# A change to a kernel

A Trainium2 kernel in raw Bass. Each change is traced through the code before it is run; then its result is given, and at the end why.

## The inputs

From the reference program:

~~~python
D_MODEL = 1024
BATCH = 1
SEQ = 256
DEPTH = 1
N_MIXERS = 4
CHUNK = 64
CONV_K = 5
PLE_DIM = 256
GDN_QK_HEADS = 8
GDN_V_HEADS = 16
GDN_HEAD_DIM = 128
GDN_KEY_WIDTH = GDN_QK_HEADS * GDN_HEAD_DIM
GDN_VAL_WIDTH = GDN_V_HEADS * GDN_HEAD_DIM
GDN_CONV_CH = 2 * GDN_KEY_WIDTH + GDN_VAL_WIDTH
GDN_IN = GDN_CONV_CH + GDN_VAL_WIDTH + 4 * GDN_V_HEADS
M2_D_INNER = 2 * D_MODEL
M2_HEAD_DIM = 64
M2_HEADS = M2_D_INNER // M2_HEAD_DIM
M2_GROUPS = 4
M2_HEADS_PER_GROUP = M2_HEADS // M2_GROUPS
M2_STATE = 128
M2_CONV_CH = M2_D_INNER + 2 * M2_GROUPS * M2_STATE
M2_IN = M2_D_INNER + M2_CONV_CH + 2 * M2_HEADS
HG_EXPAND = 128
HG_HEADS = D_MODEL // HG_EXPAND
HG_WIDTH = HG_HEADS * HG_EXPAND
HG_IN = 5 * HG_WIDTH
GLA_HEADS = 4
GLA_KEY_WIDTH = D_MODEL // 2
GLA_VAL_WIDTH = D_MODEL
GLA_K = GLA_KEY_WIDTH // GLA_HEADS
GLA_V = GLA_VAL_WIDTH // GLA_HEADS
GLA_GATE_RANK = 16
GLA_GATE_TEMP = 16.0
GLA_IN = 2 * GLA_KEY_WIDTH + 2 * GLA_VAL_WIDTH + 2 * GLA_GATE_RANK
def setup_inputs(seed=0):
    out = dict(first_inputs(seed))
    for name, value in second_inputs(seed + 1).items():
        if name != "x":
            out[name + "_2"] = value
    return out
def setup_inputs(seed=0):
    import zlib
    import numpy as np
    out = dict(_drawn_inputs(seed))
    spreads = {}
    factors = {'gdn_norm_w': 2.805,
     'moe_b_group': 8.0,
     'moe_b_router': 4.663,
     'e_norm_2': 2.729,
     'e_g_head_2': 4.725,
     'e_s_pool_2': 5.519,
     'o_norm_2': 3.845,
     'o_g_kv_2': 8.0,
     'o_g_q_2': 8.0,
     'o_g_k_2': 8.0}
    for name, (base, spread) in spreads.items():
        noise = np.random.default_rng([zlib.crc32(name.encode()), seed]).standard_normal(out[name].shape)
        drawn = base * np.exp(spread * noise) if base else spread * noise
        out[name] = jnp.asarray(drawn.astype(out[name].dtype))
    for name, factor in factors.items():
        out[name] = (out[name] * factor).astype(out[name].dtype)
    return out
~~~

## The kernel

This version passes the check below. Parts that the changes do not touch are left out, as marked.

~~~python
import numpy as np
import concourse.bass as bass
from concourse import mybir
F32 = mybir.dt.float32
ALU = mybir.AluOpType
ACT = mybir.ActivationFunctionType
AX, AXY = mybir.AxisListType.X, mybir.AxisListType.XY
P = 128
T = 256
NT = T // P
D = 1024
KT = D // P
UC = 256
QKH, VH, HD = 8, 16, 128
REP = VH // QKH
TAPS = 5
# ... lines 17 to 20 left out
CH, CD = 16, 64
IH, IDIM = 4, 64
CAP = 32
GRP = 4
# ... lines 25 to 28 left out
RING = (15, 14, 13, 12, 11, 10, 4, 5, 9, 8, 7, 6, 16, 17, 0, 1, 2, 3, 18, 19)
# ... lines 30 to 34 left out
NSLOT = 20
# ... lines 36 to 54 left out
        self.sem, self.base, self.step, self.n = sem, base, step, 0
    def up(self):
        self.n += self.step
        return self.sem, self.step
# ... lines 59 to 67 left out
    def of(self, engine, name, step=1):
# ... lines 69 to 79 left out
def constants():
# ... lines 81 to 83 left out
    half = P // 2
# ... lines 85 to 129 left out
class Build:
    def __init__(self, nc, ins, out):
# ... lines 132 to 136 left out
        self.ps = nc.alloc_psum_tensor("ps", [P, 8, 512], F32)
        self.slots = nc.alloc_sbuf_tensor("slots", [P, 6, KT, UC], F32)
# ... lines 139 to 141 left out
        self.bias_rows = nc.dram_tensor("bias_rows", (CH, 2 * T), F32, kind="Internal").ap()
        self.x = nc.alloc_sbuf_tensor("x", [P, NT, D], F32)
        self.xt = nc.alloc_sbuf_tensor("xt", [P, KT, T], F32)
# ... lines 145 to 166 left out
    def bank(self, b, n=512, at=0):
        return self.ps[:, b, at:at + n]
    def four(self, b):
        return self.bank(b).rearrange("p (n j) -> p n j", n=4)
    def two(self, b, n=512):
        return self.bank(b, n).rearrange("p (n t) -> p n t", n=2)
# ... lines 173 to 191 left out
        M, groups, done = self.nc.tensor, 4 // halves, []
# ... lines 193 to 208 left out
        M = self.nc.tensor
# ... lines 210 to 218 left out
    def turn_scalar(self, dst, ktiles, banks, turned, kept, scale=None):
        A, n = self.nc.scalar, len(banks)
# ... lines 221 to 230 left out
        al, g, new = self.alloc, Place(), self.signals.of
# ... lines 232 to 234 left out
        g.egc, g.neg = (al(n, [P, 2, 2, VH]) for n in ("egc", "neg"))
# ... lines 236 to 244 left out
        g.S, g.Sd = al("S", [P, 2, REP, P]), al("Sd", [P, 2, REP, P])
# ... lines 246 to 263 left out
        g.cn, g.vv = al("cn", [P, 4, T]), al("vv", [P, 2, T])
# ... lines 265 to 272 left out
        g.step = ((0, 0), (1, 0), (1, 1), (0, 1))
# ... lines 274 to 301 left out
        g.cleared2, g.masked, g.blank = (new("POOL", n) for n in ("w_cleared", "level_masked", "blank_made"))
# ... lines 303 to 309 left out
        SP, I = self.nc.sync, self.ins
# ... lines 311 to 369 left out
    def gdn_tensor(self, g):
        M, c, bank, ps = self.nc.tensor, self.c, self.bank, self.ps
        ident, hx, hq = c["ident"], g.halves, g.quarters
# ... lines 373 to 519 left out
        def turn_out(h):
            M.wait_ge(*g.o_scaled(h + 1))
            if h + 3 < QKH:
                M.wait_ge(*g.sums_kept(h + 4))
            else:
                M.wait_ge(*(g.v_kept(h + 2) if h + 2 <= QKH else self.y_made(2 * (QKH - 1))))
            for cc in range(2):
                for v in range(REP):
                    q = M.transpose(bank(2, P, (cc * 2 + v) * P), g.os[:, cc, v, :], ident)
            q.then_inc(*g.o_turned.up())
# ... lines 530 to 534 left out
        for half in range(2):
# ... lines 536 to 565 left out
        for part in range(2):
# ... lines 567 to 578 left out
        for part in range(2):
            project_half(1, 1, part)
        for part in range(2):
# ... lines 582 to 697 left out
        M, s, t = self.nc.tensor, OUT_SLOTS[0][cg], part // 2
# ... lines 699 to 710 left out
        M, s = self.nc.tensor, OUT_SLOTS[1][cg]
# ... lines 712 to 720 left out
    def gdn_scalar(self, g):
        A, bank, two, col, ps, hx = self.nc.scalar, self.bank, self.two, self.col, self.ps, g.halves
# ... lines 723 to 729 left out
        def unfold(row, b):
            src = bank(b, T).rearrange("p (c x i) -> p c x i", c=2, x=2)
# ... lines 732 to 763 left out
        def cross(h):
# ... lines 765 to 767 left out
            for x in range(2):
                for a in range(2):
                    p, w = g.quarters[2 * x + a], a ^ x
                    src = bank(4, 256).rearrange("p (c z i) -> p c z i", c=2, z=4)[p, :, 2 * w:2 * w + 2]
                    q = A.activation(g.W[h % 3][p, :, 2 * w:2 * w + 2, 32 * (1 - a):32 * (2 - a)], src, ACT.Copy,
                                     scale=-1.0)
# ... lines 774 to 778 left out
        def scale_keys(h, n):
# ... lines 780 to 784 left out
            for v in range(REP):
                q = A.activation(g.kk[h % 2][:, n, v, :], g.ktm[:, cc, :], ACT.Copy,
                                 scale=g.rates[:, h, cc, 2 + w, v:v + 1])
            q.then_inc(*g.kk_made.up())
        def decay_state(h, n):
            cc, w = g.step[n]
            A.wait_ge(*g.s_kept(3 * h + n))
            for x in range(2):
                for v in range(REP):
                    q = A.activation(g.Sd[:, w ^ x, v, :], g.S[:, w ^ x, v, :], ACT.Copy,
                                     scale=g.eg[:, x, cc, w ^ x, 2 * h + v:2 * h + v + 1])
            q.then_inc(*g.s_decayed.up())
        def silu(h):
            A.wait_ge(*g.qk_conv(2 * h + 2))
            if h > 2:
                A.wait_ge(*g.reads(3 * (h - 3) + 3))
            for cc in range(2):
                q = A.activation(g.cv[h % 3][:, :, cc * P:(cc + 1) * P].rearrange("p z (x i) -> p z x i", x=2),
                                 self.chunks(g.cn[:, 0:2], cc), ACT.Silu)
            q.then_inc(*g.qk_silu.up())
# ... lines 805 to 841 left out
        def keep_v(h):
            A.wait_ge(*g.v_turned(h + 1))
            A.wait_ge(*g.norms(h + 1))
            for cc in range(2):
                q = A.activation(g.vtm[h % 2][:, cc].rearrange("p v e -> p (v e)"), bank(2, 256, cc * 256), ACT.Copy,
                                 scale=g.invk[:, h, cc:cc + 1])
# ... lines 848 to 873 left out
        def keep_out(h):
            A.wait_ge(*g.o_turned(h + 1))
            src = bank(2).rearrange("p (c v x i) -> p c v x i", c=2, v=REP, x=2)
            y = self.yt[:, 2 * h:2 * h + 2, :]
            for cc in range(2):
                A.activation(self.chunks(y, cc), src[:, cc], ACT.Copy, scale=g.nw[:, 0:1]).then_inc(
                    *self.y_made.up())
# ... lines 881 to 967 left out
    def gdn_vector(self, g):
        V, bank, ps, hx, c = self.nc.vector, self.bank, self.ps, g.halves, self.c
# ... lines 970 to 983 left out
        def conv(h, pair, tap):
# ... lines 985 to 989 left out
            for s in (2 * pair, 2 * pair + 1):
                src, w = g.raw[:, s, tap:tap + T], g.cw[:, h, s * TAPS + tap:s * TAPS + tap + 1]
# ... lines 992 to 1077 left out
        def out(h, n):
            cc, w = g.step[n]
            V.wait_ge(*g.avs(4 * h + n + 1))
            o, src = g.o[h % 2][:, cc].rearrange("p v e -> p (v e)"), bank(7, 256, 256)
# ... lines 1082 to 1215 left out
        al, g, new = self.alloc, Place(), self.signals.of
# ... lines 1217 to 1221 left out
        g.lg = al("lg", [P, NT, NG])
# ... lines 1223 to 1231 left out
        g.pt, g.lnf = al("pt", [P, 2, T]), al("lnf", [P, 2, 2, KT])
# ... lines 1233 to 1243 left out
        g.half = lambda b: self.bank(b).rearrange("p (k s) -> p k s", k=KT // 2)
# ... lines 1245 to 1308 left out
        SP, I = self.nc.sync, self.ins
# ... lines 1310 to 1325 left out
        SP, I = self.nc.sync, self.ins
# ... lines 1327 to 1335 left out
    def moe_tensor(self, g):
        M, bank, c = self.nc.tensor, self.bank, self.c
        FT, NG = HID // P, GROUPS + EXPERTS
        def turn_raw(u):
            t, k0, n, b, added = g.raw_units[u]
# ... lines 1341 to 1346 left out
        def route(u):
            t, k0, n, b, added = g.raw_units[u]
# ... lines 1349 to 1392 left out
        M, bank = self.nc.tensor, self.bank
# ... lines 1394 to 1405 left out
    def hidden_tensor(self, g, i):
        M, bank, c, FT = self.nc.tensor, self.bank, self.c, HID // P
        for half in range(2):
            slots = self.step_slots(i, half)
# ... lines 1410 to 1438 left out
    def step_slots(self, i, j):
        slots = [RING[(12 * i + 4 * j + e) % NSLOT] for e in range(GRP)]
# ... lines 1441 to 1443 left out
    def down(self, g, i):
        M, FT = self.nc.tensor, HID // P
        slots = self.step_slots(i, 2)
# ... lines 1447 to 1463 left out
        M = self.nc.tensor
# ... lines 1465 to 1473 left out
    def moe_scalar(self, g):
        A = self.nc.scalar
        A.preload_act_table_set("natural_log_exp_and_others")
        def keep_raw(u):
            t, k0, n, b, added = g.raw_units[u]
# ... lines 1479 to 1481 left out
        def scale_rows(t):
            A.wait_ge(*g.nm_made(t + 1))
            A.wait_ge(*g.raw_turned(2 + 3 * t))
            A.activation(self.x[:, t], self.x[:, t], ACT.Identity, scale=g.stats[:, t, 25:26],
                         bias=g.nm[:, t:t + 1]).then_inc(*g.scaled.up())
# ... lines 1487 to 1499 left out
        for k in range(4):
            q = A.activation(g.xg[:, k], self.bank(0, P, k * P), ACT.Identity, scale=g.lnf[:, 0, 0, k:k + 1],
                             bias=g.lnf[:, 0, 1, k:k + 1])
        q.then_inc(*g.xg_a.up())
    def hidden_scalar(self, g, i):
        A = self.nc.scalar
# ... lines 1506 to 1519 left out
        A = self.nc.scalar
# ... lines 1521 to 1525 left out
        M = self.nc.tensor
# ... lines 1527 to 1532 left out
    def norm_scalar(self, g, row, t):
        A, var = self.nc.scalar, g.stats[:, t, 25:26]
        n = 2 * row + t + 1
        A.wait_ge(*g.var(n))
        A.activation(var, var, ACT.Ln, bias=self.col(1)).then_inc(*g.var_ln.up())
        A.wait_ge(*g.var_ln(n))
        A.activation(var, var, ACT.Exp, scale=-0.5).then_inc(*g.var_exp.up())
    def norm_kept_scalar(self, g, row, t, bank):
        A = self.nc.scalar
        A.wait_ge(*g.route_in(3))
        A.wait_ge(*g.turned(2 * t + 1))
        for k in range(4):
            q = A.activation(self.xt[:, k, t * P:(t + 1) * P], self.bank(bank, P, k * P), ACT.Identity,
                             scale=g.lnf[:, row, 0, k:k + 1], bias=g.lnf[:, row, 1, k:k + 1])
        q.then_inc(*g.xt_kept.up())
    def norm_kept_vector(self, g, row, t, bank):
        V = self.nc.vector
# ... lines 1550 to 1556 left out
        V, st = self.nc.vector, g.stats
# ... lines 1558 to 1563 left out
        V, st, x = self.nc.vector, g.stats, self.x[:, t]
# ... lines 1565 to 1567 left out
        V, x, w, b = self.nc.vector, self.x[:, t], g.rows[:, 0], g.rows[:, 1]
# ... lines 1569 to 1579 left out
    def moe_vector(self, g):
        V, c, bank, m = self.nc.vector, self.c, self.bank, g.m
        NG = GROUPS + EXPERTS
        def v(q):
            q.then_inc(*g.step.up())
            V.wait_ge(*g.step.last())
# ... lines 1586 to 1630 left out
        lg, g1, e1, e2, o1, o2 = g.lg, g.g1, g.e1, g.e2, g.o1, g.o2
# ... lines 1632 to 1686 left out
    def hidden_vector(self, g, i):
        V, bank = self.nc.vector, self.bank
# ... lines 1689 to 1698 left out
        V.wait_ge(*g.silu(i + 1))
# ... lines 1700 to 1702 left out
        if i + 1 < STEPS:
            V.wait_ge(*g.gathered(i + 2))
            V.tensor_copy(g.xg[:, 4:8], g.half(1)).then_inc(*g.xg_v.up())
    def high_out(self, g, i):
        V = self.nc.vector
# ... lines 1708 to 1722 left out
        M, FT, bank = self.nc.tensor, HID // P, self.bank
# ... lines 1724 to 1755 left out
    def spill_scalar(self, g):
        A, FT = self.nc.scalar, HID // P
        for j in range(KT // 2):
            A.wait_ge(*g.spill_x_turned(j + 1))
            A.activation(self.xt[:, 2 * j:2 * j + 2, :], self.two(j), ACT.Copy).then_inc(*g.spill_x_kept.up())
# ... lines 1761 to 1771 left out
        V = self.nc.vector
# ... lines 1773 to 1806 left out
    def moe_end_vector(self, g):
        V = self.nc.vector
        V.wait_ge(g.spill_over.sem, 1)
        def add(t):
            V.wait_ge(*(g.scattered(STEPS) if t else g.first_half(1)))
            x = self.x[:, t].rearrange("p (a n) -> p a n", a=2)
            V.scalar_tensor_tensor(x, x, ALPHA, self.ps[:, 4 + 2 * t:6 + 2 * t], ALU.mult, ALU.add).then_inc(
# ... lines 1814 to 1826 left out
        al, g, new = self.alloc, Place(), self.signals.of
# ... lines 1828 to 1844 left out
        M, n2 = self.nc.tensor, self.norm2
# ... lines 1846 to 1875 left out
        M = self.nc.tensor
# ... lines 1877 to 1882 left out
    def embed_scalar(self, g):
        A = self.nc.scalar
        def gate(cg):
            A.wait_ge(*g.projected[cg])
            A.activation(g.sg[:, cg], self.bank(4 + cg).rearrange("p (t n) -> p t n", t=NT), ACT.Sigmoid).then_inc(
                *g.gates.up())
# ... lines 1889 to 1912 left out
        V = self.nc.vector
# ... lines 1914 to 1924 left out
        al, g, new = self.alloc, Place(), self.signals.of
# ... lines 1926 to 1937 left out
        g.diag, g.rrow, g.gf = al("diag", [P, NT, P]), al("rrow", [P, T]), al("gf", [P, T])
# ... lines 1939 to 1967 left out
    def even_sync(self, g):
        SP, I = self.nc.sync, self.ins
# ... lines 1970 to 1972 left out
        SP.dma_start(self.slots[:, 4].rearrange("p a b -> p (a b)")[:, 0:n], I["c_pool"]).then_inc(
# ... lines 1974 to 1977 left out
        SP.dma_start(g.bif[:, :], I["e_b_if_2"].to_broadcast([P, 2 * AH])).then_inc(*g.loaded.up())
# ... lines 1979 to 1990 left out
    def even_tensor(self, g):
        M, c, bank = self.nc.tensor, self.c, self.bank
        g.qk_done = [self.first_unit]
        for i in range(2):
            for s in range(4):
                if (i, s) == (0, 0):
                    M.wait_ge(*g.diag_made(1))
# ... lines 1998 to 2000 left out
                    q.then_inc(*g.r_spread.up())
                    continue
                if i > 0:
                    M.wait_ge(*g.raw_made(s + 1))
# ... lines 2005 to 2024 left out
        M.wait_ge(*g.raw_made(8))
# ... lines 2026 to 2037 left out
        M.wait_ge(*g.silu(2))
# ... lines 2039 to 2069 left out
        def pool(i):
            b = i % 2
            if i >= 2:
                M.wait_ge(*g.p_kept(i - 1))
# ... lines 2074 to 2078 left out
        def mix(i):
            b = i % 2
            M.wait_ge(*g.p_kept(i + 1))
# ... lines 2082 to 2142 left out
        M = self.nc.tensor
# ... lines 2144 to 2150 left out
        M, done = self.nc.tensor, []
# ... lines 2152 to 2162 left out
    def even_scalar(self, g):
        A, bank = self.nc.scalar, self.bank
        r = self.rms[:, 8:8 + NT]
        A.wait_ge(*g.sums_made(1))
        A.activation(r, r, ACT.Ln, scale=1.0 / D, bias=self.col(0)).then_inc(*g.st_ln.up())
        A.wait_ge(*g.st_ln(1))
        A.activation(r, r, ACT.Exp, scale=-0.5).then_inc(*g.st_exp.up())
        A.wait_ge(*g.r_spread(1))
        A.activation(g.rrow[:, :], bank(5, T), ACT.Copy).then_inc(*g.rrow_kept.up())
        A.wait_ge(*g.gates_f(1))
        A.activation(g.gf[0:2 * AH, :], self.ps[0:2 * AH, 4, 0:T], ACT.Copy).then_inc(*g.gf_kept.up())
        A.wait_ge(*g.abs_made(1))
        A.activation(g.l2[:, :, :], g.l2[:, :, :], ACT.Exp, scale=-1.0).then_inc(*g.abs_exp.up())
        A.wait_ge(*g.abs_exp(1))
        A.activation(g.l2[:, :, :], g.l2[:, :, :], ACT.Ln, bias=1.0).then_inc(*g.soft_ln.up())
        for i in range(2):
            A.wait_ge(*g.convolved(8 * i + 8))
            o = g.qk[:, 8 * i:8 * i + 8, :]
            A.activation(o, o, ACT.Silu).then_inc(*g.silu.up())
        for cg in range(4):
            A.wait_ge(*g.projected[cg])
            for t in range(NT):
                q = A.activation(g.pj[:, 0, t, cg * UC:(cg + 1) * UC], bank(cg, UC, t * UC), ACT.Copy,
                                 scale=r[:, t:t + 1])
# ... lines 2187 to 2197 left out
        for n in range(4, 20):
# ... lines 2199 to 2202 left out
            for t in range(NT):
                q = A.activation(dst[:, t], bank(i % 4, UC, t * UC), ACT.Silu if i < 8 else ACT.Copy,
                                 scale=r[:, t:t + 1])
# ... lines 2206 to 2229 left out
        A.activation(g.mm[:, 5], g.mm[:, 5], ACT.Ln, scale=1.0 / AD, bias=self.col(0)).then_inc(*g.h_ln.up())
        A.wait_ge(*g.h_ln(1))
        A.activation(g.mm[:, 5], g.mm[:, 5], ACT.Exp, scale=-0.5).then_inc(*g.h_exp.up())
# ... lines 2233 to 2242 left out
    def even_vector(self, g):
        V, c, bank = self.nc.vector, self.c, self.bank
        def v(q):
            q.then_inc(*g.step.up())
            V.wait_ge(*g.step.last())
# ... lines 2248 to 2254 left out
            q = V.tensor_scalar(g.diag[:, t], c["ident"], r[:, t:t + 1], None, ALU.mult)
        q.then_inc(*g.diag_made.up())
        V.wait_ge(*g.raw_clear(1))
        V.wait_ge(*g.loaded(5))
        V.wait_ge(*g.rrow_kept(1))
        fg = g.gt[:, :, AH:2 * AH]
        for i in range(2):
# ... lines 2262 to 2264 left out
            for s in range(4):
# ... lines 2266 to 2268 left out
                V.tensor_tensor(g.raw[:, 2 * s:2 * s + 2, 3:3 + T], bank(s).rearrange("p (n t) -> p n t", n=2),
                                g.rrow[:, :].unsqueeze(1).to_broadcast([P, 2, T]), ALU.mult).then_inc(*g.raw_made.up())
                V.wait_ge(*g.raw_made(4 * i + s + 1))
                for tap in range(4):
                    for n in range(2):
                        j = 2 * s + n
                        o, src = g.qk[:, 8 * i + j, :], g.raw[:, j, tap:tap + T]
                        if tap == 0:
                            V.tensor_scalar(o, src, g.cws[:, j, 0:1], None, ALU.mult).then_inc(*g.tap.up())
                        else:
                            V.wait_ge(*g.tap(24 * i + 6 * s + 2 * (tap - 1) + n + 1))
                            V.scalar_tensor_tensor(o, src, g.cws[:, j, tap:tap + 1], o, ALU.mult, ALU.add).then_inc(
# ... lines 2281 to 2294 left out
        V.tensor_copy(g.ab[:, :, :, :], g.ai[:, :, :].unsqueeze(3).to_broadcast([P, NT, AH, P])).then_inc(
# ... lines 2296 to 2298 left out
        for t in range(NT):
# ... lines 2300 to 2308 left out
            for h in range(AH):
                src = bank(4 + h // 2, T, (h % 2) * T) if t == 1 else bank(6, P, h * P)
# ... lines 2311 to 2315 left out
            V.reciprocal(mm[:, 4, t], mm[:, 4, t]).then_inc(*g.w_made.up())
# ... lines 2317 to 2325 left out
        for i in range(4):
            V.wait_ge(*(g.mix_done if i == 3 else g.mixed(i + 1)))
            cols = g.pj[:, 2, :, i * UC:(i + 1) * UC]
            V.tensor_tensor(cols, cols, bank(2 + i % 2).rearrange("p (t n) -> p t n", t=NT), ALU.mult).then_inc(
# ... lines 2330 to 2337 left out
        for i in range(4):
            V.wait_ge(*g.out_done[i])
            cols = self.x[:, :, i * UC:(i + 1) * UC]
            V.tensor_tensor(cols, cols, bank(i).rearrange("p (t n) -> p t n", t=NT), ALU.add).then_inc(
                *self.even_added.up())
    def odd(self):
        al, g, new = self.alloc, Place(), self.signals.of
        self.top = 0
        g.late_at = al("late", [P, const_map("late")[1]])
# ... lines 2347 to 2355 stand in the diff
        g.s4, g.rl, g.work, g.best = al("s4", [P, 4]), al("rl", [P, IH, T]), al("work", [P, T]), al("best", [P, 8])
        g.mask, g.sh, g.qn = al("mask", [P, NT, T]), al("sh", [P, NT, CH]), al("qn", [P, NT, CH])
        g.lgs = [al(f"lg{n}", [P, 4, T]) for n in range(2)]
        g.pt = al("weights", [P, 4, NT, P])
        g.mx, g.dn = al("mx", [P, NT, CH]), al("dn", [P, NT, CH])
        g.fcol = lambda at: (lambda k: g.feat[:, at + k:at + k + 1])
        g.late = self.c["late"].rearrange("p (t s) -> p t s", t=NT)
        g.pairs = ((5, 7), (4, 6))
# ... lines 2364 to 2387 stand in the diff
        self.odd_tensor(g)
        self.odd_scalar(g)
        self.odd_vector(g)
        self.odd_gpsimd(g)
        for i in range(4):
            cols = slice(i * UC, (i + 1) * UC)
            self.nc.sync.wait_ge(*g.added(i + 1))
            self.nc.sync.dma_start(self.out.rearrange("a (n p) d -> p (a n) d", p=P)[:, :, cols],
                                   self.x[:, :, cols]).then_inc(*self.stored.up())
        self.nc.sync.wait_ge(*self.stored(4))
    def odd_sync(self, g):
        SP, I = self.nc.sync, self.ins
# ... lines 2400 to 2402 left out
        for t in range(NT):
            src = bass.AP(self.bias_rows.tensor, P, [[1, P], [2 * T, CH], [1, (t + 1) * P]])
            SP.dma_start(g.tb[t][:, :, :], src).then_inc(*g.bias_in.up())
# ... lines 2406 to 2410 left out
    def odd_tensor(self, g):
        M, c, bank = self.nc.tensor, self.c, self.bank
# ... lines 2413 to 2425 left out
        M.matmul(self.ps[0:CH, 7, :], g.rb[:, :], c["onehot"][0:BUCKETS, :], start=True, stop=True).then_inc(
# ... lines 2427 to 2435 left out
        M.wait_ge(*g.diag_made(1))
        for t in range(NT):
            q = M.matmul(bank(0, P, t * P), c["ones"], g.diag[:, t], start=True, stop=True, skip_group_check=True)
        q.then_inc(*g.r_spread.up())
# ... lines 2440 to 2445 left out
        M.wait_ge(*g.kit_made(1))
        M.wait_ge(*g.c_kept(1))
        M.wait_ge(*g.bias_kept(1))
        for t in range(NT):
            S = (t + 1) * P
# ... lines 2451 to 2455 left out
        g.q_done, g.z_done, g.out_done = [], [], []
        def queries(i):
            M.wait_ge(*self.arrived[i](self.multiplied[i].n + 1))
            if i > 1:
                M.wait_ge(*g.q_kept(i - 1))
            for n in range(2):
                for k in range(KT):
                    q = M.matmul(bank(2 + i % 2, T, n * T), self.slots[:, i, k, n * P:(n + 1) * P], self.xt[:, k, :],
# ... lines 2464 to 2466 left out
        def query_sums(i):
            M.wait_ge(*g.q_kept(i + 1))
            for n in range(2):
                for t in range(NT):
                    q = M.matmul(bank(6, 2, t * CH + 4 * i + 2 * n), g.q_squares[:, 2 * i + n, t * P:(t + 1) * P],
                                 c["columns"][:, 6:8], start=True, stop=True, skip_group_check=True)
            q.then_inc(*g.q_sums.up())
        def expand(s, t):
            w = self.slots[:, s].rearrange("p a b -> p (a b)").rearrange("p (f n) -> p f n", f=2)
            b0 = 2 * (s - 4) + 4 * t
            for b in range(2):
                for f in range(2):
                    m = M.matmul(bank(b0 + b), g.ckt[:, f, t * P:(t + 1) * P],
                                 w[:, f, b * 512:(b + 1) * 512], start=(f == 0), stop=(f == 1),
# ... lines 2481 to 2493 stand in the diff
        def logits(n):
            t, i = n // 4, n % 4
            S = (t + 1) * P
            if n == 0:
                M.wait_ge(*g.q_kept(4))
                M.wait_ge(*g.k_kept(4))
            else:
                M.wait_ge(*g.biased(n))
            for j in range(4):
                h = 4 * i + j
                r = slice(CD * (h % 2), CD * (h % 2) + CD)
                q = M.matmul(bank(h % 2, S, (j // 2) * S), g.qT[r, h // 2, t * P:(t + 1) * P],
                             g.kT[r, h // 2, 0:S], start=True, stop=True, skip_group_check=True)
# ... lines 2507 to 2513 stand in the diff
                M.wait_ge(*g.expand_kept(4))
            for j in range(4):
                for s in range(t + 1):
                    q = M.transpose(bank(2 + j // 2, P, ((j % 2) * 2 + s) * P), lg[:, j, s * P:(s + 1) * P],
                                    c["ident"])
            q.then_inc(*g.p_turned.up())
        def values(n):
            t, i = n // 4, n % 4
            M.wait_ge(*g.p_kept(n + 1))
            if n == 4:
# ... lines 2524 to 2548 stand in the diff
                g.out_done.append(self.multiplied[i].last())
        g.out_banks = (5, 3, 4, 0)
        queries(0)
        M.wait_ge(*g.relu(2))
        M.wait_ge(*g.c_norm(1))
        self.turn_tensor(g.ck, 2, [4], g.c_turned, g.c_cols)
        queries(1)
        query_sums(0)
        M.wait_ge(*g.c_cols(1))
# ... lines 2558 to 2564 left out
        M.wait_ge(*g.expand_kept(2))
        M.wait_ge(*g.scaled(1))
        self.turn_tensor(g.kk, KT, [4, 5], g.k_turned, g.k_kept)
# ... lines 2568 to 2571 left out
        M.wait_ge(*g.q_ln(1))
        expand(5, 1)
        logits(1)
        gates(0)
        gates(1)
        for n in range(4 * NT - 1):
            if n > 0:
                logits(n + 1)
# ... lines 2580 to 2600 stand in the diff
            for t in range(NT):
                for k0 in (0, 4):
                    out_product(i, t, k0)
    def odd_scalar(self, g):
        A, bank = self.nc.scalar, self.bank
        r = self.rms[:, 8:8 + NT]
        A.wait_ge(*g.sums_made(1))
        A.activation(r, r, ACT.Ln, scale=1.0 / D, bias=self.col(0)).then_inc(*g.st_ln.up())
        A.wait_ge(*g.st_ln(1))
        A.activation(r, r, ACT.Exp, scale=-0.5).then_inc(*g.st_exp.up())
        A.wait_ge(*g.bias(1))
        A.activation(g.fb[:, :], self.ps[0:CH, 7, :], ACT.Copy).then_inc(*g.bias_kept.up())
        A.wait_ge(*g.index(1))
        A.activation(g.qit[:, :, :], self.two(5), ACT.Copy)
        A.activation(g.kit[:, :], bank(6, T), ACT.Copy)
        A.wait_ge(*g.rr_made(1))
# ... lines 2617 to 2622 stand in the diff
            S = (t + 1) * P
            A.wait_ge(*g.scores(t + 1))
            if t > 0:
                A.wait_ge(*g.masked(2 * t - 1))
            for h in range(IH):
                q = A.activation(g.rl[:, h, 0:S], bank(g.pairs[t][h % 2], S, (h // 2) * S), ACT.Relu,
                                 scale=IDIM ** -0.5)
# ... lines 2630 to 2635 left out
        for t in range(NT):
            q = A.activation(g.s4[:, t:t + 1], g.s4[:, t:t + 1], ACT.Ln, scale=1.0 / UC, bias=g.eps[:, 0, t:t + 1])
        q.then_inc(*g.c_ln.up())
        A.wait_ge(*g.c_ln(1))
        A.activation(g.s4[:, 0:NT], g.s4[:, 0:NT], ACT.Exp, scale=-0.5).then_inc(*g.c_exp.up())
        A.wait_ge(*g.c_exp(1))
        for t in range(NT):
            q = A.activation(g.ck[:, t], g.ck[:, t], ACT.Copy, scale=g.s4[:, t:t + 1])
        q.then_inc(*g.c_norm.up())
        def keep_queries(i):
            A.wait_ge(*g.q_done[i])
            A.activation(g.qT[:, 2 * i:2 * i + 2, :], self.two(2 + i % 2), ACT.Copy, scale=g.feat[:, F_Q:F_Q + 1])
            A.activation(g.q_squares[:, 2 * i:2 * i + 2, :], self.two(2 + i % 2), ACT.Square).then_inc(*g.q_kept.up())
        def expand(s, t, dst):
            b0 = 2 * (s - 4) + 4 * t
# ... lines 2651 to 2664 stand in the diff
            for j in range(4):
                h = 4 * i + j
                lg = g.lgs[n % 2][:, j, 0:(t + 1) * P]
                q = A.activation(lg, lg, ACT.Exp, bias=g.mx[:, t, h:h + 1], accum_out=g.dn[:, t, h:h + 1])
            q.then_inc(*g.exps.up())
        def keep_weights(n):
            t = n // 4
            A.wait_ge(*g.p_turned(n + 1))
            if n > 0:
                A.wait_ge(*g.products(n))
            for b in range(2):
# ... lines 2676 to 2686 stand in the diff
        expand(4, 0, g.kk)
        expand(4, 1, g.kk)
        keep_queries(2)
        A.wait_ge(*g.squares(1))
        A.activation(g.sh[:, :, :], g.sh[:, :, :], ACT.Ln, scale=1.0 / CD, bias=self.col(0)).then_inc(*g.s_ln.up())
        A.wait_ge(*g.s_ln(1))
        A.activation(g.sh[:, :, :], g.sh[:, :, :], ACT.Exp, scale=-0.5).then_inc(*g.s_exp.up())
        keep_queries(3)
        self.turn_scalar(g.kT, KT, [4, 5], g.k_turned, g.k_kept, lambda k: g.feat[:, F_K:F_K + 1])
        A.wait_ge(*g.q_sums(4))
        qn = g.qn[:, :, :].rearrange("p t h -> p (t h)")
        for t in range(NT):
            q = A.activation(g.qn[:, t], bank(6, CH, t * CH), ACT.Ln, bias=g.eps[:, 1, t:t + 1])
        q.then_inc(*g.q_ln.up())
        A.wait_ge(*g.q_ln(1))
        A.activation(qn, qn, ACT.Exp, scale=-0.5).then_inc(*g.q_exp.up())
        expand(5, 0, g.vv)
        expand(5, 1, g.vv)
# ... lines 2705 to 2718 stand in the diff
            q.then_inc(*g.step.up())
            V.wait_ge(*g.step.last())
        r = self.rms[:, 8:8 + NT]
        V.wait_ge(*self.x_squared(2 * 4))
        V.tensor_reduce(g.eps[:, 1], self.rms[:, 0:8].rearrange("p (t c) -> p t c", t=NT), AX, ALU.add)
        V.tensor_reduce(r, self.rms[:, 0:8].rearrange("p (t c) -> p t c", t=NT), AX, ALU.add).then_inc(
            *g.sums_made.up())
        V.wait_ge(*g.sums_made(1))
        V.tensor_scalar(g.eps[:, 0], g.eps[:, 1], 1e-6 / D, 1e-12, ALU.mult, ALU.add)
        v(V.tensor_scalar(g.eps[:, 1], g.eps[:, 1], 64e-6 / D, 64e-12, ALU.mult, ALU.add))
        V.wait_ge(*g.st_exp(1))
# ... lines 2730 to 2736 stand in the diff
        V.tensor_tensor(g.kit[:, :], g.kit[:, :], bank(0, T), ALU.mult).then_inc(*g.kit_made.up())
        for t in range(NT):
            S = (t + 1) * P
            V.wait_ge(*g.relu(t + 1))
            wk, mk = g.work[:, 0:S], g.mask[:, t, 0:S]
# ... lines 2742 to 2746 left out
            q.then_inc(*g.masked.up())
            V.wait_ge(*g.masked(2 * t + 1))
# ... lines 2749 to 2753 left out
            V.tensor_tensor(mk, wk, g.late[:, t, 0:S], ALU.subtract).then_inc(*g.masked.up())
        byh = lambda x: x.rearrange("p (h d) -> p h d", h=CH)
        squares = g.pq[:, 0].rearrange("p t (h d) -> p t h d", h=CH)
        V.wait_ge(*g.expand_kept(2))
        keys = g.kk[:, :, :].rearrange("p t (h d) -> p t h d", h=CH)
        v(V.tensor_tensor(squares, keys, keys, ALU.mult))
        V.tensor_reduce(g.sh[:, :, :], squares, AX, ALU.add).then_inc(*g.squares.up())
        V.wait_ge(*g.s_exp(1))
        for t in range(NT):
            q = V.tensor_tensor(keys[:, t], keys[:, t], g.sh[:, t].unsqueeze(2).to_broadcast([P, CH, CD]), ALU.mult)
        q.then_inc(*g.scaled.up())
        def maxima(n):
            t, i = n // 4, n % 4
            S, lg = (t + 1) * P, g.lgs[n % 2]
            V.wait_ge(*g.bias_masked(n + 1))
            V.wait_ge(*g.logits(n + 1))
            if n == 0:
                V.wait_ge(*g.q_exp(1))
            if n > 1:
                V.wait_ge(*g.p_turned(n - 1))
            for j in range(4):
                h = 4 * i + j
                q = V.scalar_tensor_tensor(lg[:, j, 0:S], bank(h % 2, S, (j // 2) * S), g.qn[:, t, h:h + 1],
                                           g.tb[t][:, h, ::-1], ALU.mult, ALU.add)
            q.then_inc(*g.biased.up())
            V.wait_ge(*g.biased(n + 1))
# ... lines 2780 to 2836 stand in the diff
            V.tensor_tensor(cols, cols, self.two(g.out_banks[i]), ALU.add).then_inc(*g.added.up())
    def odd_gpsimd(self, g):
        G = self.nc.gpsimd
        G.wait_ge(*g.bias_in(2))
        for t in range(NT):
            S = (t + 1) * P
            G.wait_ge(*g.masked(2 * t + 2))
            for i in range(4):
                o = g.tb[t][:, 4 * i:4 * i + 4, :]
                G.tensor_tensor(o, o, g.mask[:, t, 0:S][:, ::-1].unsqueeze(1).to_broadcast([P, 4, S]),
# ... lines 2847 to 2850 left out
def layout(I):
    A = {}
# ... lines 2853 to 2856 left out
    heads = []
    for h in range(QKH):
        parts = [np.concatenate([sec["q"][:, h * HD:(h + 1) * HD], sec["k"][:, h * HD:(h + 1) * HD]], 1),
                 sec["v"][:, h * UC:(h + 1) * UC], sec["z"][:, h * UC:(h + 1) * UC]]
        heads.append(np.stack([pack_units(q)[0, 0] for q in parts]))
    cols = lambda w: pack_units(w)[0]
# ... lines 2863 to 2906 left out
    I = {k: np.asarray(v) for k, v in inputs.items()}
    A = layout(I)
    for k in KEEP:
        A[k] = I[k]
# ... lines 2911 to 2920 left out
    A = arrays_of(inputs)
# ... lines 2922 to 2926 left out
~~~

## The check

Each version is built for the chip and then run in the instruction-level simulator with its race detector on. The run must end, and the outputs must be finite and agree with the reference within bounds. A version can fail by a data race, a semaphore race, a deadlock, NaN or inf, wrong values, a read of memory that it has not written, or a refusal by the build. The simulator fills memory that was never written with NaN and refuses most reads of bytes that still belong to an earlier tile. The race detector takes semaphore waits and drains, with what follows from them, as order. Queue order serves between TensorE's matmuls and transposes, except in the row-tile case below; on another engine it does not order a compute instruction's write after an earlier compute instruction's read, whatever the distance. It also counts as data races, when nothing orders them, two engines on one PSUM bank and 32-partition quadrant, reads included; two matmuls from different row tiles of one tiling mode into one bank and quadrant; and two Pool instructions in which different Q7 cores both read or both write the same 16 partitions, the cores being counted from each operand's start partition. A wait on an engine's compute instruction covers its earlier compute instructions. Most reads of SBUF or PSUM bytes last written under another tensor's name are refused, padding included.

## Change 1, to the kernel above

~~~diff
--- before.py
+++ after.py
@@ -2347,9 +2347,10 @@
         self.const_views("late", g.late_at)
         self.top, g.feat = self.even_top, self.even_feat
         g.wki, g.rb = al("wki", [P, KT, 132]), al("rb", [BUCKETS, CH])
-        g.eps, g.neg, g.rr, g.diag = al("eps", [P, 2, NT]), al("neg", [P, NT]), al("rr", [P, NT]), al("diag", [P, NT, P])
+        g.eps, g.rr, g.diag = al("eps", [P, 2, NT]), al("rr", [P, NT]), al("diag", [P, NT, P])
         g.pq, g.fb = al("pq", [P, 2, NT, D]), al("fb", [CH, 2 * T])
         g.xn, g.kk, g.vv = (al(n, [P, NT, D]) for n in ("xn", "kk", "vv"))
+        g.rrow = al("rrow", [P, T])
         g.tb = [al(f"tb{t}", [P, CH, (t + 1) * P]) for t in range(NT)]
         g.ck, g.ckt = al("ck", [P, NT, UC]), al("ckt", [P, 2, T])
         g.qit, g.kit, g.wi = al("qit", [P, 2, T]), al("kit", [P, T]), al("wi", [P, NT, IH])
@@ -2364,24 +2365,27 @@
         g.z_banks = (6, 7, 7, 4)
         g.qT, g.kT = self.yt[:, 0:8], self.yt[:, 8:16]
         g.q_squares = g.xn[:, :, :].rearrange("p t d -> p (t d)").rearrange("p (k t) -> p k t", k=KT)
+        g.ot = g.q_squares
+        g.zt, g.ze = (g.pq[:, a].rearrange("p t d -> p (t d)").rearrange("p (k t) -> p k t", k=KT) for a in (1, 0))
         g.bias_out, g.bias_in = (new("SP", n, 16) for n in ("bias_rows_stored", "bias_tiles_in"))
         (g.r_spread, g.bias, g.index, g.scores, g.c_turned, g.expanded, g.q_sums, g.k_turned, g.logits, g.p_turned,
-         g.products, g.out_turned) = (
+         g.products, g.shares_spread) = (
             new("PE", n) for n in ("odd_norms_spread", "bias_rows", "index_product", "index_scores", "c_turned",
                                    "expanded", "q_sums", "k_turned", "logits_product", "weights_turned",
-                                   "values_product", "out_turned"))
+                                   "values_product", "shares_spread"))
         (g.st_ln, g.st_exp, g.bias_kept, g.index_kept, g.c_kept, g.relu, g.c_sq, g.c_ln, g.c_exp,
-         g.c_norm, g.q_kept, g.c_cols, g.z_kept, g.expand_kept, g.s_ln, g.s_exp, g.k_kept, g.exps, g.p_kept,
-         g.out_kept, g.q_ln, g.q_exp) = (
+         g.c_norm, g.q_kept, g.c_cols, g.z_step, g.z_sigmoid, g.expand_kept, g.s_ln, g.s_exp, g.k_kept, g.exps, g.p_kept,
+         g.q_ln, g.q_exp, g.rrow_kept) = (
             new("ACT", n) for n in ("st_ln", "st_exp", "bias_kept", "index_kept", "c_kept", "relu_kept",
                                     "c_squares", "c_ln", "c_exp", "c_normed", "q_kept", "c_cols_kept",
-                                    "z_kept", "expanded_kept", "squares_ln", "squares_exp",
-                                    "k_cols_kept", "weights_exp", "weights_kept", "out_cols_kept",
-                                    "q_squares_ln", "q_squares_exp"))
-        (g.sums_made, g.diag_made, g.rr_made, g.kit_made, g.step, g.masked, g.squares, g.scaled, g.biased, g.maxed, g.raw_made, g.z_made, g.gate_made,
+                                    "z_step", "z_sigmoid", "expanded_kept", "squares_ln", "squares_exp",
+                                    "k_cols_kept", "weights_exp", "weights_kept",
+                                    "q_squares_ln", "q_squares_exp", "norms_kept"))
+        (g.sums_made, g.diag_made, g.rr_made, g.kit_made, g.step, g.masked, g.squares, g.scaled, g.biased, g.maxed, g.shared, g.share_made, g.first_kept, g.z_kept, g.z_made, g.gate_made,
          g.out_made, g.added) = (
             new("DVE", n) for n in ("odd_square_sums", "odd_diagonal_made", "factors_made", "index_keys_scaled", "vector_step", "mask_made", "squares_made", "k_scaled",
-                                    "logits_biased", "maxima_made", "out_rows_kept", "z_silu", "out_gate",
+                                    "logits_biased", "maxima_made", "weights_normed", "shares_made", "first_out_kept", "z_kept",
+                                    "z_silu", "out_gate",
                                     "out_made", "odd_added"))
         g.bias_masked, = (new("POOL", n) for n in ("bias_masked",))
         self.odd_sync(g)
@@ -2481,13 +2485,13 @@
                                  skip_group_check=True)
             m.then_inc(*g.expanded.up())
         def gates(part):
-            u, t, k0 = part // 4, part % 4 // 2, 4 * (part % 2)
+            u, n, k0 = part // 4, part % 4 // 2, 4 * (part % 2)
             if part % 4 == 0:
                 M.wait_ge(*self.arrived[u](self.multiplied[u].n + 1))
-                M.wait_ge(*(g.expand_kept(4), g.expand_kept(4), g.z_kept(2), g.raw_made(1))[u])
+                M.wait_ge(*(g.expand_kept(4), g.expand_kept(4), g.z_kept(2), g.out_made(1))[u])
             for k in range(k0, k0 + 4):
-                q = M.matmul(bank(g.z_banks[u], UC, t * UC), self.xt[:, k, t * P:(t + 1) * P], self.slots[:, u, k, :],
-                             start=(t == 0 and k == 0), stop=(k == KT - 1), skip_group_check=True)
+                q = M.matmul(bank(g.z_banks[u], T, n * T), self.slots[:, u, k, n * P:(n + 1) * P], self.xt[:, k, :],
+                             start=(n == 0 and k == 0), stop=(k == KT - 1), skip_group_check=True)
             if part % 4 == 3:
                 q.then_inc(*self.multiplied[u].up())
                 g.z_done.append(self.multiplied[u].last())
@@ -2507,7 +2511,7 @@
             q.then_inc(*g.logits.up())
         def turn_weights(n):
             t, lg = n // 4, g.lgs[n % 2]
-            M.wait_ge(*g.exps(n + 1))
+            M.wait_ge(*(g.shared(n + 1) if t == 0 else g.exps(n + 1)))
             if n > 0:
                 M.wait_ge(*g.p_kept(n))
             else:
@@ -2524,25 +2528,28 @@
                 M.wait_ge(*g.z_kept(1))
             if n == 6:
                 M.wait_ge(*g.z_kept(3))
-            for j in range(4):
-                h = 4 * i + j
+            for k in (2 * i, 2 * i + 1):
                 for s in range(t + 1):
-                    q = M.matmul(bank(4 + 2 * t + h // 8, CD, (h % 8) * CD), g.pt[:, j, s, :],
-                                 g.vv[:, s, h * CD:(h + 1) * CD], start=(s == 0), stop=(s == t),
-                                 skip_group_check=True)
+                    for h in (2 * k, 2 * k + 1):
+                        r = slice(CD * (h % 2), CD * (h % 2) + CD)
+                        q = M.matmul(self.ps[r, 4 + 2 * t + k // 4, (k % 4) * P:(k % 4 + 1) * P],
+                                     g.vv[:, s, h * CD:(h + 1) * CD], g.pt[:, h % 4, s, :], start=(s == 0),
+                                     stop=(s == t), skip_group_check=True)
             q.then_inc(*g.products.up())
-        def turn_out(n, b):
-            t, half = n // 2, n % 2
-            M.wait_ge(*g.out_made(n + 1))
-            for k in range(4):
-                q = M.transpose(bank(b, P, k * P), g.xn[:, t, (4 * half + k) * P:(4 * half + k + 1) * P], c["ident"])
-            q.then_inc(*g.out_turned.up())
+        def spread_shares(half, b):
+            M.wait_ge(*g.share_made(half + 1))
+            for h in range(8):
+                r = slice(CD * (h % 2), CD * (h % 2) + CD)
+                q = M.matmul(self.ps[r, b, h // 2 * P:(h // 2 + 1) * P],
+                             g.dn[:, 1, 8 * half + h:8 * half + h + 1].to_broadcast([P, CD]), c["ident"], start=True,
+                             stop=True, skip_group_check=True)
+            q.then_inc(*g.shares_spread.up())
         def out_product(i, t, k0):
             if t == 0 and k0 == 0:
                 M.wait_ge(*self.arrived[i](self.multiplied[i].n + 1))
-            M.wait_ge(*g.out_kept(2 * t + k0 // 4 + 1))
+            M.wait_ge(*g.out_made(2 * t + k0 // 4 + 1))
             for k in range(k0, k0 + 4):
-                q = M.matmul(bank(g.out_banks[i], UC, t * UC), self.xt[:, k, t * P:(t + 1) * P], self.slots[:, i, k, :],
+                q = M.matmul(bank(g.out_banks[i], UC, t * UC), g.ot[:, k, t * P:(t + 1) * P], self.slots[:, i, k, :],
                              start=(t == 0 and k == 0), stop=(k == KT - 1), skip_group_check=True)
             if t == 1 and k0 > 0:
                 q.then_inc(*self.multiplied[i].up())
@@ -2580,21 +2587,21 @@
             gates(2 * n + 2)
             turn_weights(n)
             gates(2 * n + 3)
+            if n == 4 * NT - 2:
+                M.wait_ge(*g.first_kept(1))
+                spread_shares(0, 5)
             values(n)
-        M.wait_ge(*g.raw_made(1))
-        turn_out(0, 5)
+        M.wait_ge(*g.gate_made(1))
+        out_product(0, 0, 0)
         turn_weights(4 * NT - 1)
-        out_product(0, 0, 0)
+        spread_shares(1, 1)
+        out_product(0, 0, 4)
         values(4 * NT - 1)
-        turn_out(1, 0)
-        turn_out(2, 1)
-        out_product(0, 0, 4)
         out_product(1, 0, 0)
         out_product(1, 0, 4)
-        turn_out(3, 2)
         out_product(0, 1, 0)
+        out_product(1, 1, 0)
         out_product(0, 1, 4)
-        out_product(1, 1, 0)
         out_product(1, 1, 4)
         M.wait_ge(*g.z_kept(4))
         for i in range(2, 4):
@@ -2617,6 +2624,8 @@
         for t in range(NT):
             q = A.activation(g.wi[:, t], bank(6, IH, T + t * IH), ACT.Copy, scale=g.rr[:, t:t + 1])
         q.then_inc(*g.index_kept.up())
+        A.wait_ge(*g.r_spread(1))
+        A.activation(g.rrow[:, :], bank(0, T), ACT.Copy).then_inc(*g.rrow_kept.up())
         A.wait_ge(*g.c_done)
         A.activation(g.ck[:, :, :], self.two(4), ACT.Copy).then_inc(*g.c_kept.up())
         for t in range(NT):
@@ -2651,14 +2660,14 @@
             A.wait_ge(*g.expanded(2 * (s - 4) + t + 1))
             A.activation(dst[:, t].rearrange("p (b n) -> p b n", b=2), self.ps[:, b0:b0 + 2], ACT.Copy).then_inc(
                 *g.expand_kept.up())
-        def keep_gates(u):
-            A.wait_ge(*g.z_done[u])
-            cols = slice(u * UC, (u + 1) * UC)
-            for t in range(NT):
-                src = bank(g.z_banks[u], UC, t * UC)
-                A.activation(g.pq[:, 1, t, cols], src, ACT.Copy, scale=r[:, t:t + 1])
-                q = A.activation(g.pq[:, 0, t, cols], src, ACT.Exp, scale=g.neg[:, t:t + 1])
-            q.then_inc(*g.z_kept.up())
+        def sigmoid(u):
+            e = g.ze[:, 2 * u:2 * u + 2, :]
+            A.wait_ge(*g.z_kept(u + 1))
+            A.activation(e, g.zt[:, 2 * u:2 * u + 2, :], ACT.Exp, scale=-1.0).then_inc(*g.z_step.up())
+            A.wait_ge(*g.z_step(2 * u + 1))
+            A.activation(e, e, ACT.Ln, bias=1.0).then_inc(*g.z_step.up())
+            A.wait_ge(*g.z_step(2 * u + 2))
+            A.activation(e, e, ACT.Exp, scale=-1.0).then_inc(*g.z_sigmoid.up())
         def weights(n):
             t, i = n // 4, n % 4
             A.wait_ge(*g.maxed(n + 1))
@@ -2676,11 +2685,6 @@
                 q = A.activation(g.pt[:, 2 * b:2 * b + 2, 0:t + 1], bank(2 + b).rearrange(
                     "p (h s j) -> p h s j", h=2, s=2)[:, :, 0:t + 1], ACT.Copy)
             q.then_inc(*g.p_kept.up())
-        def keep_out(n, b):
-            t, half = n // 2, n % 2
-            A.wait_ge(*g.out_turned(n + 1))
-            A.activation(self.xt[:, 4 * half:4 * half + 4, t * P:(t + 1) * P], self.four(b), ACT.Copy).then_inc(
-                *g.out_kept.up())
         keep_queries(0)
         self.turn_scalar(g.ckt, 2, [4], g.c_turned, g.c_cols, g.fcol(F_KV))
         keep_queries(1)
@@ -2705,14 +2709,10 @@
         for n in range(4 * NT):
             if n > 0:
                 keep_weights(n - 1)
+            weights(n)
             if n % 2 == 1:
-                keep_gates(n // 2)
-            weights(n)
-        keep_out(0, 5)
+                sigmoid(n // 2)
         keep_weights(4 * NT - 1)
-        keep_out(1, 0)
-        keep_out(2, 1)
-        keep_out(3, 2)
     def odd_vector(self, g):
         V, c, bank = self.nc.vector, self.c, self.bank
         def v(q):
@@ -2730,7 +2730,6 @@
         for t in range(NT):
             q = V.tensor_scalar(g.diag[:, t], c["ident"], r[:, t:t + 1], None, ALU.mult)
         q.then_inc(*g.diag_made.up())
-        V.tensor_scalar(g.neg[:, :], r, -1.0, None, ALU.mult)
         V.scalar_tensor_tensor(g.rr[:, :], r, IH ** -0.5, r, ALU.mult, ALU.mult).then_inc(*g.rr_made.up())
         V.wait_ge(*g.index_kept(1))
         V.wait_ge(*g.r_spread(1))
@@ -2780,57 +2779,69 @@
             m = g.mx[:, t, 4 * i:4 * i + 4]
             v(V.tensor_reduce(m, lg[:, :, 0:S], AX, ALU.max))
             V.tensor_scalar(m, m, -1.0, None, ALU.mult).then_inc(*g.maxed.up())
+        def share_first(n):
+            lg, d = g.lgs[n % 2][:, :, 0:P], g.dn[:, 0, 4 * n:4 * n + 4]
+            V.wait_ge(*g.exps(n + 1))
+            v(V.reciprocal(d, d))
+            V.tensor_tensor(lg, lg, d.unsqueeze(2).to_broadcast([P, 4, P]), ALU.mult).then_inc(*g.shared.up())
+        def keep_gates(u):
+            V.wait_ge(*g.z_done[u])
+            V.wait_ge(*g.rrow_kept(1))
+            V.tensor_tensor(g.zt[:, 2 * u:2 * u + 2, :], self.two(g.z_banks[u]),
+                            g.rrow[:, :].unsqueeze(1).to_broadcast([P, 2, T]), ALU.mult).then_inc(*g.z_kept.up())
         def silu(u):
-            z, e = (g.pq[:, a, :, u * UC:(u + 1) * UC] for a in (1, 0))
-            V.wait_ge(*g.z_kept(u + 1))
-            v(V.tensor_scalar(e, e, 1.0, None, ALU.add))
-            v(V.reciprocal(e, e))
-            V.tensor_tensor(z, z, e, ALU.mult).then_inc(*g.z_made.up())
-        def half_of(t, half):
-            return slice(half * 512, half * 512 + 512), slice(half * 8, half * 8 + 8)
-        def first_rows():
-            V.wait_ge(*g.products(4))
-            V.wait_ge(*g.exps(4))
-            v(V.reciprocal(g.dn[:, 0], g.dn[:, 0]))
-            V.tensor_tensor(byh(g.xn[:, 0]), self.ps[:, 4:6].rearrange("p b (h d) -> p (b h) d", h=8),
-                            g.dn[:, 0].unsqueeze(2).to_broadcast([P, CH, CD]), ALU.mult).then_inc(*g.raw_made.up())
-        def gate_first(half):
-            cols, heads = half_of(0, half)
+            z = g.zt[:, 2 * u:2 * u + 2, :]
+            V.wait_ge(*g.z_sigmoid(u + 1))
+            V.tensor_tensor(z, z, g.ze[:, 2 * u:2 * u + 2, :], ALU.mult).then_inc(*g.z_made.up())
+        part = lambda a, t, half: a[:, 4 * half:4 * half + 4, t * P:(t + 1) * P]
+        def out_rows(t, half, src):
             V.wait_ge(*g.z_made(2 * half + 2))
-            V.wait_ge(*g.raw_made(1))
-            V.tensor_tensor(g.xn[:, 0, cols], g.xn[:, 0, cols], g.pq[:, 1, 0, cols], ALU.mult).then_inc(*g.out_made.up())
-        def gate_second(half):
-            cols, heads = half_of(1, half)
+            if t > 0:
+                V.wait_ge(*g.gate_made(half + 1))
+            V.tensor_tensor(part(g.ot, t, half), src, part(g.zt, t, half), ALU.mult).then_inc(*g.out_made.up())
+        def share(half):
+            d = g.dn[:, 1, 8 * half:8 * half + 8]
+            V.wait_ge(*g.exps(2 * half + 6))
+            V.reciprocal(d, d).then_inc(*g.share_made.up())
+        def gate(half, b):
+            z = part(g.zt, 1, half)
             V.wait_ge(*g.z_made(2 * half + 2))
-            V.wait_ge(*g.exps(2 * half + 6))
-            v(V.reciprocal(g.dn[:, 1, heads], g.dn[:, 1, heads]))
-            z = g.pq[:, 1, 1, cols].rearrange("p (h d) -> p h d", h=8)
-            V.tensor_tensor(z, z, g.dn[:, 1, heads].unsqueeze(2).to_broadcast([P, 8, CD]), ALU.mult).then_inc(
-                *g.gate_made.up())
-        def second_rows(half):
-            cols, heads = half_of(1, half)
-            V.wait_ge(*g.products(2 * half + 6))
-            V.wait_ge(*g.gate_made(half + 1))
-            V.tensor_tensor(g.xn[:, 1, cols], bank(6 + half), g.pq[:, 1, 1, cols], ALU.mult).then_inc(*g.out_made.up())
+            V.wait_ge(*g.shares_spread(half + 1))
+            V.tensor_tensor(z, z, self.four(b), ALU.mult).then_inc(*g.gate_made.up())
         maxima(0)
         maxima(1)
+        share_first(0)
+        keep_gates(0)
         maxima(2)
+        share_first(1)
         silu(0)
         maxima(3)
+        share_first(2)
+        keep_gates(1)
         maxima(4)
-        first_rows()
+        share_first(3)
         silu(1)
-        gate_first(0)
+        V.wait_ge(*g.products(2))
+        out_rows(0, 0, self.four(4))
         maxima(5)
+        V.wait_ge(*g.products(4))
+        V.tensor_copy(part(g.ot, 0, 1), self.four(5)).then_inc(*g.first_kept.up())
+        keep_gates(2)
         maxima(6)
+        silu(2)
         maxima(7)
-        silu(2)
-        gate_second(0)
+        share(0)
+        keep_gates(3)
+        gate(0, 5)
+        share(1)
         silu(3)
-        gate_first(1)
-        second_rows(0)
-        gate_second(1)
-        second_rows(1)
+        V.wait_ge(*g.first_kept(1))
+        out_rows(0, 1, part(g.ot, 0, 1))
+        V.wait_ge(*g.products(6))
+        out_rows(1, 0, self.four(6))
+        gate(1, 1)
+        V.wait_ge(*g.products(8))
+        out_rows(1, 1, self.four(7))
         for i in range(4):
             V.wait_ge(*g.out_done[i])
             cols = self.x[:, :, i * UC:(i + 1) * UC]
~~~

### Trace

Step 1. The hunks, in order.
- Allocation: `g.neg` ([P, NT]) goes and `g.rrow` ([P, T]) comes after `vv`.
- Views and signals: `g.ot` is a view of `xn`; `g.zt`, `g.ze` are views of `pq[:, 1]`, `pq[:, 0]`. PE gets `shares_spread`; ACT gets `z_step`, `z_sigmoid`, `rrow_kept`; DVE gets `shared`, `share_made`, `first_kept` and takes over `z_kept`.
- `gates`: operands swapped, so output is feature-major; u=3 waits on `out_made(1)`.
- `turn_weights`: waits on `shared` for t=0.
- `values`, `spread_shares`, `out_product`: feature-major outputs in banks 4 to 7; shares in banks 5 and 1; `g.ot` as stationary operand.
- PE tail: reordered.
- ACT: a new read of bank 0 into `rrow`; `keep_gates` and `keep_out` removed, `sigmoid` added, loop reordered.
- DVE: the `neg` instruction removed; normalising, gating and output steps rewritten.

Step 2. Allocation. The growth is 1024 bytes less 8 per partition, and no total can be formed from the printed lines. `rrow` has one printed writer, the ACT copy from bank 0, and its readers wait on `rrow_kept(1)`. `diag` was likewise allocated under one name in both the even and odd phases; the allocator's body is left out. Buffers after `vv` move up, but ACT's first odd work waits on `sums_made(1)`, which DVE issues after its even-phase work, and `bias_kept` follows it on ACT.

Step 3. `gates`. Parts 4u to 4u+3 serve u. Part 0 has n=0, k=0..3 with `start` on the first; part 2 has n=1, columns 256..511, no `start`. The first matmul cleared the bank's bits, so those columns overwrite first and then accumulate. The result is `[feature 2u+n, token]`, which is how `zt[:, 2u:2u+2, :]` is filled. Part 12 (u=3, bank 4) is issued at n=5 and waits on `out_made(1)`, the DVE read of bank 4. Part 8 reuses bank 7 after `z_kept(2)`. No fault.

Step 4. `values`. For n=4: t=1, k=0,1, s=0,1. Matmuls go s=0 head 0 (partitions 0..63), s=0 head 1 (64..127), then s=1 for both. Could the second `start` clear the first head's bits? The Trainium skill's PSUM page makes the zero region the bank times the quadrants written; heads 0 and 1 write different quadrants, so no. The next k starts after the previous one has stopped. Contraction covers all 128 partitions, so these are column tiles, not different row tiles.

Step 5. `spread_shares`. The `[P, 1]` column of `dn` broadcast to 64 stationary columns against `ident` gives `dn[token]` on 64 partitions, in column block h//2, matching `four(b)` and `part(zt, 1, half)`. Head pairs agree. Bank 5 was read out by `first_kept(1)`; bank 1's last logits were read in `maxima(7)`, which precedes `share_made(2)` on DVE. Values and order hold.

Step 6. ACT's new read of bank 0. The added lines are `A.wait_ge(*g.r_spread(1))` and `A.activation(g.rrow[:, :], bank(0, T), ACT.Copy).then_inc(*g.rrow_kept.up())`. Who else touches bank 0 then? PE wrote it in the two matmuls ending in `r_spread`. DVE reads it too: `V.tensor_tensor(g.kit[:, :], g.kit[:, :], bank(0, T), ALU.mult).then_inc(*g.kit_made.up())`. Both take columns 0..255 of bank 0 on all 128 partitions.

Is DVE held until ACT's read ends? Just before its read it runs `V.wait_ge(*g.index_kept(1))` and `V.wait_ge(*g.r_spread(1))`. `index_kept` is incremented by the last `wi` activation, which stands before the new ACT read; a wait covers an engine's earlier instructions, not a later one. `rrow_kept(1)` is first awaited in `keep_gates(0)`, long afterwards.

Is ACT held until DVE's read ends? Before its read ACT waits on `rr_made(1)`, incremented by the DVE instruction before the `kit` multiply, and on `r_spread(1)` from PE. Neither follows from `kit_made(1)`. The hunk prints this stretch without a gap on both engines: on ACT from the `wi` loop to `c_kept`, on DVE from `diag_made` to the `kit` read.

So after `index_kept(1)` and `r_spread(1)` both engines are free to read bank 0 together. The Trainium skill's PSUM page counts ScalarE read with VectorE read on one bank and quadrant as a collision, and the check counts reads too. This unordered pair is a data race.

Step 7. Could PE order them indirectly? It waits on `kit_made(1)` and `c_kept(1)` before the scores, but both come after the two reads, so it orders later work only. The race stands. The previous code had only the DVE read among the printed accesses here.

Step 8. The pipeline, for deadlock. First trip: `share_first(0)` needs `exps(1)`; PE `turn_weights(0)` needs `shared(1)`; then part 3 meets `keep_gates(0)`, and ACT's `sigmoid(0)` follows `weights(1)`. Middle trip, n=3: part 8 waits on `z_kept(2)`, which DVE reaches before `maxima(4)`; `turn_weights(3)` waits on `shared(4)`, which needs `exps(4)` from ACT's n=3. n=5: part 12 needs `out_made(1)`, issued before `maxima(5)`; `logits(6)` already waits on `biased(6)` from `maxima(5)`. Last trip, n=6: `spread_shares(0, 5)` needs `share_made(1)`, after `maxima(7)`, whose `logits(7)` is issued earlier on PE. In the tail, `spread_shares(1, 1)` needs `share_made(2)`, hence `exps(8)`, which ACT reaches before `sigmoid(3)`; `out_product(0, 0, 4)` needs `out_made(2)`, which asks nothing of later PE work. No cycle appears.

Step 9. Remaining places. `sigmoid` is exp(-ln(1+exp(-z))), with `z_step(2u+1)` and `z_step(2u+2)` between its steps; it equals the earlier reciprocal. `out_made` runs (0,0), (0,1), (1,0), (1,1), matching `2 * t + k0 // 4 + 1`. `out_product(0, 0, 0)` takes bank 5 after `gate_made(1)`; bank 3 follows `p_kept(8)` through `values(7)`; bank 4 follows `z_kept(4)`. `ot` overwrites `q_squares` after `products(2)`, which lies behind the query sums on PE.

Step 10. Weighing. The only fault found is ACT and DVE both reading PSUM bank 0 after `r_spread(1)` with nothing between them. It does not depend on data, and no printed wait closes it. Space and the allocator stay unseen. The forecast is that the race detector reports a PSUM bank conflict between the `rrow` copy and the `kit` multiply.

Verdict before the run: it fails with a data race (chance of passing: 4 in 100).

### Result

The version failed with a data race.

~~~text
PsumBankConflict: PSUM bank conflict (core 0): DVE READ(ps) and the earlier Activation READ(ps) both use PSUM bank 0, partitions 0-31, and nothing orders them: the earlier instruction is Activation instruction #774 and engine DVE is only synchronized with Activation instructions through #773.
Prior Instruction I-11680 : ACT Activation wait:S[keys]>=17 out=[dt.float32@arena_set+13286:[[27500, 128], [1, 256]]] in=[dt.float32@ps_set:[[4096, 128], [1, 256]], 0, 1, 0] func=ActivationFunctionType.Copy  update:S[qk_kept]++1
Current Instruction I-11858 : DVE TensorTensor wait:S[keys]>=17 out=[dt.float32@arena_set+21222:[[27500, 128], [1, 256]]] in=[dt.float32@arena_set+21222:[[27500, 128], [1, 256]], dt.float32@ps_set:[[4096, 128], [1, 256]]] op=AluOpType.mult  update:S[state_kept]++1
~~~

## Trying a fix

Step 6 found this fault: the ACT read I-11680, instruction #774, is the new `rrow` copy, and the DVE read I-11858 is the `kit` multiply. Both wait `S[keys]>=17`, and DVE is synchronized only through #773. DVE must also wait on `rrow_kept(1)`.

~~~diff
--- before.py
+++ after.py
@@ -2734,4 +2734,5 @@
         V.wait_ge(*g.index_kept(1))
         V.wait_ge(*g.r_spread(1))
+        V.wait_ge(*g.rrow_kept(1))
         V.tensor_tensor(g.kit[:, :], g.kit[:, :], bank(0, T), ALU.mult).then_inc(*g.kit_made.up())
         for t in range(NT):
~~~

DVE now starts its bank 0 read after the ACT copy has completed, so the reported pair is ordered. The copy needs only `rr_made(1)` and `r_spread(1)`, and DVE has already issued what both depend on, so the wait closes no cycle. No count or space total changes. The remaining risk is a second fault that this early one hid in the rewritten pipeline; a retrace of its banks and signals shows none, which makes a pass likely. Chance of passing: 84 in 100.

The patched version passed the check.

The run confirms that the wait on `rrow_kept(1)` closes the conflict, and that the rewritten pipeline passes in the simulator; the patched version was not run on a chip. The patch cures the fault: the two reads can no longer overlap. The multiply could also take `g.rrow[:, :]` after the same wait. The forecast's "needs only" is false: ACT also passes `A.wait_ge(*g.index(1))` first, which DVE's `index_kept(1)` wait already covers.

## Why change 1 failed

The deciding rule comes from the check and is confirmed by the message: two engines on one bank and quadrant conflict, reads included. Before the change the printed code had only DVE reading bank 0 there, and its wait on `r_spread(1)` ordered it after PE's write.

A chip would be harmed when the reads overlap: the Trainium skill's PSUM page measures ScalarE-read with VectorE-read raising `PSUM_COLLISION` and returning wrong data.

The trace in hindsight. Step 6 decided it, and step 7 rightly rules out an order through PE; both conclusions hold. Step 6 is wrong only in saying that the hunk prints the DVE stretch up to the `kit` read: the hunk ends at `V.wait_ge(*g.r_spread(1))`, and the multiply is the next line of the kernel listing, so the stretch still has no gap.

Step 2 leaves the allocator's body unseen, and step 9's ordering of the query sums rests partly on left-out lines. The patched version's pass settles both doubts, and the deadlock question of step 8, for the simulator only.

To carry over. When a change adds a second engine's read of a PSUM bank and quadrant, check that a wait, direct or through another engine, puts one read after the completion of the other. A wait that both share on the writer, or on the instruction just before the other's read, does not by itself order the two reads.
